# A change to a kernel

A Trainium2 kernel in raw Bass. Each change is traced through the code before it is run; then its result is given, and at the end why.

## The inputs

From the reference program:

~~~python
D_MODEL = 1024
BATCH = 1
SEQ = 256
DEPTH = 2
GRID_W = 64
HEAD_DIM = 64
EPS = 1e-6
ROPE_THETA = 10000.0
Q_BLOCK = 128
NEG_INF = -1e30
NA_HEADS = 4
NA_WIN_ROWS = 8
NA_WIN_COLS = 16
GQA_Q_HEADS = 6
GQA_KV_HEADS = 2
DIL_GROUPS = ((128, 1), (512, 4), (2048, 16))
DIL_HEADS_PER_GROUP = 2
DIL_HEADS = len(DIL_GROUPS) * DIL_HEADS_PER_GROUP
QA_W = NA_HEADS * HEAD_DIM
QB_W = GQA_Q_HEADS * HEAD_DIM
QC_W = DIL_HEADS * HEAD_DIM
KA_W = NA_HEADS * HEAD_DIM
KB_W = GQA_KV_HEADS * HEAD_DIM
KC_W = DIL_HEADS * HEAD_DIM
Q_W = QA_W + QB_W + QC_W
KV_W = KA_W + KB_W + KC_W
N_BRANCHES = 3
GATE_W = N_BRANCHES * D_MODEL
IN_W = Q_W + 2 * KV_W + GATE_W
BR_A = NA_HEADS * HEAD_DIM
BR_B = GQA_Q_HEADS * HEAD_DIM
BR_C = DIL_HEADS_PER_GROUP * HEAD_DIM
BRANCH_W = BR_A + BR_B + BR_C
FFN_DIM = 2816
N_EXPERTS = 8
TOP_K = 2
EXPERT_DIM = 3584
kernel_name = 'hybrid_gated_mixer_encoder'
_drawn_inputs = setup_inputs
def setup_inputs(seed: int = 0) -> dict:
    key = jax.random.key(seed)
    ks = jax.random.split(key, 12)
    n_dense = (DEPTH + 1) // 2
    n_moe = DEPTH // 2
    f32 = jnp.float32
    nrm = jax.random.normal
    x = nrm(ks[0], (BATCH, SEQ, D_MODEL), f32)
    norm_gains = 1.0 + 0.1 * nrm(ks[1], (DEPTH, 2, D_MODEL), f32)
    w_in = nrm(ks[2], (DEPTH, D_MODEL, IN_W), f32) * D_MODEL ** -0.5
    qk_gains = 1.0 + 0.1 * nrm(ks[3], (DEPTH, 3, 2, HEAD_DIM), f32)
    na_rpb = 0.1 * nrm(ks[4], (DEPTH, NA_HEADS, 2 * NA_WIN_ROWS - 1, 2 * NA_WIN_COLS - 1), f32)
    branch_scale = jnp.concatenate([
        jnp.full((BR_A,), BR_A ** -0.5, f32),
        jnp.full((BR_B,), BR_B ** -0.5, f32),
        jnp.full((BR_C,), BR_C ** -0.5, f32)])
    w_branch = nrm(ks[5], (DEPTH, BRANCH_W, D_MODEL), f32) * branch_scale[None, :, None]
    w_out = nrm(ks[6], (DEPTH, D_MODEL, D_MODEL), f32) * D_MODEL ** -0.5
    ffn_w_gu = nrm(ks[7], (n_dense, D_MODEL, 2 * FFN_DIM), f32) * D_MODEL ** -0.5
    ffn_w_down = nrm(ks[8], (n_dense, FFN_DIM, D_MODEL), f32) * FFN_DIM ** -0.5
    moe_router = nrm(ks[9], (n_moe, D_MODEL, N_EXPERTS), f32) * D_MODEL ** -0.5
    moe_w_gu = nrm(ks[10], (n_moe, N_EXPERTS, D_MODEL, 2 * EXPERT_DIM), f32) * D_MODEL ** -0.5
    moe_w_down = nrm(ks[11], (n_moe, N_EXPERTS, EXPERT_DIM, D_MODEL), f32) * EXPERT_DIM ** -0.5
    return {'x': x, 'norm_gains': norm_gains, 'w_in': w_in, 'qk_gains': qk_gains,
            'na_rpb': na_rpb, 'w_branch': w_branch, 'w_out': w_out,
            'ffn_w_gu': ffn_w_gu, 'ffn_w_down': ffn_w_down, 'moe_router': moe_router,
            'moe_w_gu': moe_w_gu, 'moe_w_down': moe_w_down}
def setup_inputs(seed=0):
    import zlib
    import numpy as np
    out = dict(_drawn_inputs(seed))
    spreads = {}
    factors = {}
    for name, (base, spread) in spreads.items():
        noise = np.random.default_rng([zlib.crc32(name.encode()), seed]).standard_normal(out[name].shape)
        drawn = base * np.exp(spread * noise) if base else spread * noise
        out[name] = __import__('jax').numpy.asarray(drawn.astype(out[name].dtype))
    for name, factor in factors.items():
        out[name] = (out[name] * factor).astype(out[name].dtype)
    return out
~~~

## The kernel

This version passes the check below. Parts that the changes do not touch are left out, as marked.

~~~python
from contextlib import ExitStack
import numpy as np
import concourse.bass as bass
from concourse import mybir
F32 = mybir.dt.float32
F32R = mybir.dt.float32r
I32 = mybir.dt.int32
ALU = mybir.AluOpType
ACT = mybir.ActivationFunctionType
AX_X = mybir.AxisListType.X
P = 128
SEQ, D_MODEL, DEPTH = 256, 1024, 2
BLOCKS = SEQ // P
DC = D_MODEL // P
HEAD = 64
GRID_W = 64
# ... lines 17 to 20 left out
NA_HEADS, NA_WIN_ROWS, NA_WIN_COLS = 4, 8, 16
RPB_ROWS, RPB_COLS = 2 * NA_WIN_ROWS - 1, 2 * NA_WIN_COLS - 1
GQA_Q, GQA_KV = 6, 2
GQA_REP = GQA_Q // GQA_KV
DIL_GROUPS = ((128, 1), (512, 4), (2048, 16))
DIL_PER_GROUP = 2
DIL_HEADS = len(DIL_GROUPS) * DIL_PER_GROUP
Q_HEADS = NA_HEADS + GQA_Q + DIL_HEADS
K_HEADS = NA_HEADS + GQA_KV + DIL_HEADS
QK_HEADS = Q_HEADS + K_HEADS
# ... lines 31 to 33 left out
GATE_W = 3 * D_MODEL
BRANCH_W = (NA_HEADS + GQA_Q + DIL_PER_GROUP) * HEAD
OC = BRANCH_W // P
FFN = 2816
EXPERTS, EXPERT_DIM = 8, 3584
# ... lines 39 to 41 left out
COLS = 512
QKV_TILES = 2 * QKV_W // COLS
GATE_TILES = GATE_W // 256
BRANCH_TILES = D_MODEL // 256
OUT_TILES = DC // 2
# ... lines 47 to 57 left out
C_IDENT = 0
# ... lines 59 to 68 left out
def softmax_units():
    v0 = 0
    units = []
    for c in range(DIL_PER_GROUP):
        tiles = [((NA_HEADS + GQA_Q) // 2 + g, Q_HEADS // 2 + (NA_HEADS + GQA_KV) // 2 + g, c)
                 for g in range(len(DIL_GROUPS))]
        vcols = [v0 + (NA_HEADS + GQA_KV + g * DIL_PER_GROUP + c) * HEAD for g in range(len(DIL_GROUPS))]
# ... lines 76 to 78 left out
    for j in range(GQA_REP):
        for kv in range(GQA_KV):
            units.append(([(NA_HEADS // 2 + j, (Q_HEADS + NA_HEADS) // 2, kv)],
                          [v0 + (NA_HEADS + kv) * HEAD],
                          (NA_HEADS + kv * GQA_REP + j) * HEAD, "B"))
    return units
UNITS = softmax_units()
NU = len(UNITS)
# ... lines 87 to 94 stand in the diff
        tiles += [("qkv", layer, n) for n in range(QKV_TILES)]
        tiles += [("gate", layer, n) for n in range(GATE_TILES)]
        for n in range(BRANCH_TILES):
            tiles.append(("branch", layer, n))
# ... lines 99 to 115 left out
DENSE = dense_tiles()
MOE = moe_tiles()
ND = len(DENSE)
PLACE = {t: n for n, t in enumerate(DENSE)}
WIDTH = [OC * 256 if kind == "branch" else TILE for kind, _, _ in DENSE] + [TILE] * len(MOE)
# ... lines 121 to 126 stand in the diff
    dense_loads += [0] * (MOE_RING - DENSE_RING)
    with ExitStack() as ctx:
# ... lines 129 to 134 left out
        def sem(name):
            return ctx.enter_context(nc.semaphore(name))
        bank = [ctx.enter_context(nc.psum_tensor(f"bank{i}", [P, 512], F32)) for i in range(8)]
# ... lines 138 to 160 left out
        with ExitStack() as early:
# ... lines 162 to 167 left out
            prob_area = sb("prob_area", BLOCKS * 3 * SEQ, F32, early)
# ... lines 169 to 174 left out
        raw_slot = [raw[:, :] for raw, _ in slots]
        lo_slot = [lo[:, :] for _, lo in slots]
        hi_slot = [w_hi[:, s * TILE:(s + 1) * TILE] for s in range(HI_RING)]
        v_sb = v_area[:, :].rearrange("p (b n) -> p b n", b=BLOCKS)
        gatesT = gate_area[:, :].rearrange("p (i t) -> p i t", t=SEQ)
# ... lines 180 to 186 stand in the diff
        oT = pair(b_hi, b_lo, OC * SEQ, SEQ)
        mergedT = pair(a_hi, a_lo, DC * SEQ, SEQ)
        ffn_actT = [v.rearrange("p (s j) t -> p s j t", s=2) for v in pair(a_hi, a_lo, 4 * SEQ, SEQ)]
        pickedT = pair(a_hi, a_lo, DC * SLOTS, SLOTS)
        actT = [v.rearrange("p (f j) t -> p f j t", f=2) for v in pair(b_hi, b_lo, 2 * JB * SLOTS, SLOTS)]
        qkT = qkT_area[:, :].rearrange("p (c t) -> p c t", t=SEQ)
# ... lines 193 to 195 left out
        gate_yc = [a[:, 2 * SEQ:3 * SEQ] for a in (score_area, prob_area)]
        gate_yab = [a[:, 3 * SEQ:4 * SEQ] for a in (score_area, prob_area)]
        gate_sum = [a[:, 4 * SEQ:5 * SEQ] for a in (score_area, prob_area)]
        rope_a, rope_b = prob_area[:, :], probT_area[:, :]
        probT = probT_area[:, :].rearrange("p (c t) -> p c t", t=SEQ)
# ... lines 201 to 208 left out
        rsum = exp_rsum[:, :].rearrange("p (u b) -> p u b", b=BLOCKS)
        ident = cst[:, C_IDENT:C_IDENT + P]
# ... lines 211 to 231 left out
            return route[:, i * BLOCKS * EXPERTS:(i + 1) * BLOCKS * EXPERTS].rearrange("p (b e) -> p b e", b=BLOCKS)
        lg, eq, cand, is_first, lg2, is_second, sel, gate, rank, gate_t, rank_t = [route_tile(i) for i in range(11)]
# ... lines 234 to 240 stand in the diff
        slot_landed = [sem(f"slot{i}_landed") for i in range(MOE_RING)]
        hi_ready = sem("hi_ready")
        lo_ready = sem("lo_ready")
        w_used = sem("w_used")
        gainT_done, gainT_ready = sem("gainT_done"), sem("gainT_ready")
        sumsq_done, rstd_ready = sem("sumsq_done"), sem("rstd_ready")
        h_ready, xT_done = sem("h_ready"), sem("xT_done")
        hT_hi_ready, hT_ready = sem("hT_hi_ready"), sem("hT_ready")
        qkv_done, square_done, ss_done, qkv_copied = sem("qkv_done"), sem("square_done"), sem("ss_done"), sem("qkv_copied")
# ... lines 250 to 263 stand in the diff
            sem("logits_done"), sem("gap_ready"), sem("gap_exp"), sem("sel_ready"), sem("rank_done"), sem("most_ready"))
        choose_ready, weigh_ready, picked_done, picked_ready = (
            sem("weigh_ready"), sem("choose_ready"), sem("picked_done"), sem("picked_ready"))
        picked_hi, act_hi = sem("picked_hi"), sem("act_hi")
        gain_row_loaded, h_scaled = sem("gain_row_loaded"), sem("h_scaled")
        banks_read = sem("banks_read")
        placeT_done, placeT_ready = sem("placeT_done"), sem("placeT_ready")
        silu_done, act_ready, actT_done, actT_ready = sem("silu_done"), sem("act_ready"), sem("actT_done"), sem("actT_ready")
        y_hi_ready, y_ready, scattered = sem("y_hi_ready"), sem("y_ready"), sem("scattered")
        dve_step = sem("dve_step")
        pool_step = sem("pool_step")
        expert_rank = sem("expert_rank")
        x_final, stored = sem("x_final"), sem("stored")
        block = ctx.enter_context(nc.Block())
        OVER = ROUNDS > 1
        def used(layer, kind, i):
            return PLACE[(kind, layer, i)] + 1
        def moe_used(item, j):
# ... lines 282 to 287 stand in the diff
            act.wait_ge(*landed)
            if free is not None:
                act.wait_ge(w_used, free)
            nc.scalar.copy(hi_slot[n % HI_RING][:, 0:WIDTH[n]], raw[:, 0:WIDTH[n]]).then_inc(hi_ready, 1)
        def split_lo(eng, n, slot, hi_count):
            eng.wait_ge(hi_ready, hi_count)
            raw, hi, lo = [v[:, 0:WIDTH[n]] for v in (raw_slot[slot], hi_slot[n % HI_RING], lo_slot[slot])]
            eng.tensor_tensor(lo, raw, hi, ALU.subtract).then_inc(lo_ready, 1)
        class Splitter:
            def __init__(self, eng, part):
                self.eng, self.part, self.next, self.next_moe = eng, part, 0, 0
            def dense(self, upto):
                for n in range(self.next, min(upto, ND)):
                    slot = n % DENSE_RING
                    if self.part == "hi":
                        split_hi(self.eng, n, (slot_landed[slot], 16 * (n // DENSE_RING + 1)), raw_slot[slot],
                                 n - HI_RING + 1 if n >= HI_RING else None)
                    else:
                        split_lo(self.eng, n, slot, n + 1)
                    self.next = n + 1
            def moe(self, item, upto):
                for j in range(self.next_moe, min(upto, MOE_TILES)):
                    n, slot = ND + j, moe_slot(j)
                    if self.part == "hi":
                        count = item * (16 * MOE_TILES // MOE_RING) + 16 * (dense_loads[slot] + j // MOE_RING + 1)
                        split_hi(self.eng, n, (slot_landed[slot], count), raw_slot[slot],
                                 item * MOE_TILES + (n - HI_RING + 1))
                    else:
                        split_lo(self.eng, n, slot, item * MOE_TILES + (n + 1))
                    self.next_moe = j + 1
                if upto >= MOE_TILES:
                    self.next_moe = 0
# ... lines 320 to 335 left out
        def _(sp):
            def source(kind, layer, n):
                def rows(w):
                    return w.rearrange("(c p) n -> p c n", p=P)
                if kind == "qkv":
                    col = n // 2 * COLS
# ... lines 342 to 344 left out
                if kind == "branch":
                    return rows(w_branch[layer])[:, :, n * 256:(n + 1) * 256]
                if kind == "out":
                    return rows(w_out[layer])[:, 2 * n:2 * n + 2, :]
                if kind == "d":
                    return rows(ffn_w_down[layer])[:, 2 * n:2 * n + 2, :]
# ... lines 351 to 357 stand in the diff
            for n, tile in enumerate(DENSE):
                if n == 2:
                    sp.dma_start(qk_gain[:, :], qk_gains.rearrange("l a b d -> l (a b d)")[0].partition_broadcast(P))\
                        .then_inc(qk_gain_loaded, 16)
                    sp.dma_start(attn_cst[:, :], constants[:, C_BAND:]).then_inc(cst_loaded, 16)
                    sp.dma_start(cst[:, C_TRI:], constants[:, C_TRI:C_BAND]).then_inc(cst_loaded, 16)
                    sp.dma_start(router, moe_router[0].rearrange("(c p) e -> p c e", p=P)).then_inc(router_loaded, 16)
                src = source(*tile)
                dst = raw_slot[n % DENSE_RING][:, 0:int(np.prod(src.shape[1:]))]
                if n >= DENSE_RING:
                    sp.wait_ge(w_used, n - DENSE_RING + 1)
                sp.dma_start(dst.rearrange("p (c n) -> p c n", c=src.shape[1]), src)\
                    .then_inc(slot_landed[n % DENSE_RING], 16)
            def load_tile(j, e):
# ... lines 372 to 375 left out
                else:
                    col = f * COLS + (EXPERT_DIM if kind == "u" else 0)
# ... lines 378 to 382 left out
            def load_first(before, e):
                for j in range(MOE_RING):
                    sp.wait_ge(w_used, moe_used(before, MOE_TILES - MOE_RING + j))
                    load_tile(j, e)
            def load_rest(item, e):
                for j in range(MOE_RING, MOE_TILES):
                    sp.wait_ge(w_used, moe_used(item, j - MOE_RING))
# ... lines 390 to 395 left out
            sp.wait_ge(merged_ready, DEPTH * DC)
            for j in range(MOE_RING - DENSE_RING):
                load_tile(j, 0)
            for j in range(DENSE_RING):
                sp.wait_ge(w_used, ND - DENSE_RING + j + 1)
                load_tile(MOE_RING - DENSE_RING + j, 0)
            load_round(0)
            if OVER:
                sp.wait_ge(most_ready, 1)
# ... lines 405 to 413 left out
        def _(pool):
            steps = [0]
            def own(ins):
                steps[0] += 1
                ins.then_inc(pool_step, 1)
                pool.wait_ge(pool_step, steps[0])
# ... lines 420 to 433 left out
            def norm_power(k):
                for b in range(BLOCKS):
                    col = slice(b, b + 1)
# ... lines 437 to 445 left out
            def rope_tables(layer):
                pool.wait_ge(qk_gain_loaded, 16 * (layer + 1))
                if layer == 0:
                    pool.wait_ge(cst_loaded, 2 * 16)
# ... lines 450 to 468 left out
            def bias_mask(layer):
                pool.wait_ge(bias_loaded, 16 * BLOCKS * 2 * NA_HEADS * (layer + 1))
                v = bias_sb[:, :].rearrange("p (n c) -> p n c", c=GRID_W)
                nc.gpsimd.tensor_tensor(v, v, colmask.unsqueeze(1).broadcast_to([P, v.shape[1], GRID_W]),
                                        ALU.add).then_inc(bias_ready, 1)
            for layer in range(DEPTH):
                first = PLACE[("qkv", layer, 0)]
# ... lines 476 to 488 left out
            for b in range(BLOCKS):
                nc.gpsimd.tensor_tensor(h[:, b, :], h[:, b, :], gain_row, ALU.mult).then_inc(h_scaled, 1)
        @block.scalar
        def _(act):
            for_gain = qk_gains.rearrange("l a b d -> l (a b d)")
            split = Splitter(act, "hi")
# ... lines 495 to 501 stand in the diff
                    nc.scalar.activation(h[:, b, :], x[:, b, :], ACT.Square,
                                         accum_out=sumsq[:, b:b + 1]).then_inc(sumsq_done, 1)
# ... lines 504 to 513 left out
            def qkv_out(layer):
                for i in range(QKV_TILES):
                    n, b = i // 2, i % 2
                    last_tile = used(layer, "qkv", 2 * n + 1)
# ... lines 518 to 529 left out
                    if 0 < width < COLS:
                        nc.scalar.copy(qk_sb[:, b, n * COLS:QK_W], bank[i % 4][:, 0:width])
                        nc.scalar.copy(v_sb[:, b, 0:COLS - width], bank[i % 4][:, width:]).then_inc(qkv_copied, 1)
                    elif width:
                        nc.scalar.copy(qk_sb[:, b, n * COLS:(n + 1) * COLS], bank[i % 4][:, :]).then_inc(qkv_copied, 1)
# ... lines 535 to 537 left out
            def gate_out(layer, p):
                last_tile = used(layer, "gate", p)
                split.dense(last_tile + 2)
                act.wait_ge(w_used, last_tile)
                nc.scalar.copy(gatesT[:, 2 * p:2 * p + 2, :].rearrange("p i t -> p (i t)"),
                               bank[4 + p % 2][:, :]).then_inc(gate_copied, 1)
            def exponents(layer, u):
                tiles, _, _, kind = UNITS[u]
                act.wait_ge(max_ready, NU * layer + u + 1)
# ... lines 547 to 556 left out
                last.then_inc(exp_done, 1)
            def probT_out(layer, u):
                for g in range(len(UNITS[u][0])):
                    s = SCORE_TILES.index((u, g))
                    act.wait_ge(probT_done, NS * layer + s + 1)
                    if g == 0 and NU * layer + u:
# ... lines 563 to 574 stand in the diff
                    act.wait_ge(tab_ready, layer + 1)
                    act.wait_ge(qk_ready, 4 * (layer + 1))
                    act.dma_start(qk_gain[:, :], for_gain[layer + 1].partition_broadcast(P))\
# ... lines 578 to 601 stand in the diff
                    act.dma_start(gain_row, norm_gains[layer, 1].partition_broadcast(P)).then_inc(gain_row_loaded, 16)
                norm_squares(2 * layer + 1)
# ... lines 604 to 625 left out
            def expert(item, e, more):
                def act_hi_part(f):
# ... lines 628 to 630 left out
                    nc.scalar.copy(actT[0][:, f % 2].rearrange("p j t -> p (j t)"), bank[6][:, :]).then_inc(act_hi, 1)
# ... lines 632 to 655 left out
        def _(dve):
            steps = [0]
            def own(ins):
                steps[0] += 1
                ins.then_inc(dve_step, 1)
                dve.wait_ge(dve_step, steps[0])
            def norm_apply(k):
                for b in range(BLOCKS):
                    dve.wait_ge(rstd_ready, BLOCKS * k + b + 1)
                    nc.vector.tensor_scalar(h[:, b, :], x[:, b, :], rstd[:, b:b + 1], None, ALU.mult).then_inc(h_ready, 1)
                if k == 0:
# ... lines 667 to 672 stand in the diff
                        out=hT[k % 2][1][:, c, :], in0=bank[4 + c % 4][:, c // 4 * SEQ:(c // 4 + 1) * SEQ],
                        scalar=gains[:, k, c:c + 1], in1=hT[k % 2][0][:, c, :], op0=ALU.mult, op1=ALU.subtract)
                    last.then_inc(hT_ready, 1)
            def head_sums(layer, i):
# ... lines 677 to 679 left out
                nc.vector.tensor_reduce(ss[:, b, 8 * n:8 * n + heads],
                                        square[i % 2][:, 0:heads * HEAD].rearrange("p (h d) -> p h d", d=HEAD),
                                        AX_X, ALU.add).then_inc(ss_done, 1)
# ... lines 683 to 702 left out
            def qk_norm_rope(layer, qk, splits_to):
                dve.wait_ge(head_rstd_ready, 2 * layer + qk + 1)
                dve.wait_ge(qkv_copied, QKV_TILES * layer + 4 * (qk + 1))
                if qk == 0:
                    dve.wait_ge(tab_ready, layer + 1)
                lo = 0 if qk == 0 else Q_HEADS
                na, nb, ncc = NA_HEADS, (GQA_Q if qk == 0 else GQA_KV), DIL_HEADS
                for b in range(BLOCKS):
                    if b:
                        split.dense(splits_to)
                    v = qk_sb[:, b, lo * HEAD:(lo + na + nb + ncc) * HEAD].rearrange("p (h d) -> p h d", d=HEAD)
                    own(nc.vector.tensor_tensor(v, v, hr[:, b, lo:lo + na + nb + ncc].unsqueeze(2)
                                                .broadcast_to([P, na + nb + ncc, HEAD]), ALU.mult))
                    nc.vector.tensor_tensor(v[:, 0:na, :], v[:, 0:na, :],
                                            qkg[:, 0, qk, :].unsqueeze(1).broadcast_to([P, na, HEAD]), ALU.mult)
                    own(rotate(v[:, na:na + nb, :], v[:, na:na + nb, :], qk, 2, b))
                    rotate(v[:, na + nb:, :], v[:, na + nb:, :], 2 + qk, 1, b).then_inc(qk_ready, 1)
                    dve.wait_ge(qk_ready, 4 * layer + 2 * qk + b + 1)
            def masked_scores(layer, u):
                tiles, _, _, kind = UNITS[u]
                n = len(tiles) * SEQ
                if kind != "B":
                    if NU * layer + u:
                        dve.wait_ge(exp_done, NU * layer + u)
# ... lines 727 to 749 left out
                else:
                    s = SCORE_TILES.index((u, 0))
                    dve.wait_ge(score_done, NS * layer + s + 1)
# ... lines 753 to 770 stand in the diff
                    dve.wait_ge(w_used, used(layer, "branch", m // 2))
                dve.wait_ge(sigmoid_done, k + 1)
                if m >= 2:
                    dve.wait_ge(merged_ready, k - 1)
                ab, c, s = bank[4 + 2 * (m % 2)], bank[5 + 2 * (m % 2)], m % 2
                nc.vector.tensor_tensor(gate_y[s], ab[:, :].rearrange("p (b t) -> p b t", b=2),
                                        gatesT[:, m:2 * DC:DC, :], ALU.mult)
# ... lines 778 to 786 stand in the diff
                nc.vector.tensor_copy(router_hi[:, :], router_sb[:, :]).then_inc(router_hi_ready, 1)
                dve.wait_ge(router_hi_ready, 1)
                nc.vector.tensor_tensor(router_lo[:, :], router_sb[:, :], router_hi[:, :], ALU.subtract).then_inc(router_ready, 1)
            def add_residual(k, last_tile):
                for i in range(4):
# ... lines 792 to 795 left out
                    v = x[:, i // 2, (i % 2) * 512:(i % 2 + 1) * 512]
                    nc.vector.tensor_tensor(v, v, bank[i][:, :], ALU.add).then_inc(x_ready, 1)
# ... lines 798 to 830 stand in the diff
                norm_apply(2 * layer + 1)
                if layer % 2 == 0:
                    for s in range(FFN_STEPS):
                        up_tile = used(layer // 2, "u", s)
# ... lines 835 to 840 left out
                        if s >= 2:
                            dve.wait_ge(w_used, used(layer // 2, "d", s - 2))
                        hi, lo = [v[:, s % 2].rearrange("p j t -> p (j t)") for v in ffn_actT]
                        own(nc.vector.tensor_copy(hi, ffn_act[s % 2]))
                        nc.vector.tensor_tensor(lo, ffn_act[s % 2], hi, ALU.subtract).then_inc(ffn_act_ready, 1)
# ... lines 846 to 851 left out
            def greatest(logits, value, index, onehot):
                own(nc.vector.tensor_reduce(value, logits, AX_X, ALU.max))
                own(nc.vector.tensor_tensor(eq, logits, spread(value), ALU.is_ge))
                own(nc.vector.scalar_tensor_tensor(out=cand, in0=eq, scalar=-float(EXPERTS),
                                                   in1=iota8.unsqueeze(1).broadcast_to([P, BLOCKS, EXPERTS]),
# ... lines 857 to 862 stand in the diff
            own(nc.vector.tensor_copy(lg, bank[0][:, SEQ:SEQ + BLOCKS * EXPERTS].rearrange("p (b e) -> p b e", b=BLOCKS)))
            greatest(lg, v0, i0, is_first)
            own(nc.vector.scalar_tensor_tensor(out=lg2, in0=is_first, scalar=-3e38, in1=lg, op0=ALU.mult, op1=ALU.add))
# ... lines 866 to 872 stand in the diff
            own(nc.vector.tensor_tensor(w1, ex, w0, ALU.mult))
            own(nc.vector.tensor_tensor(is_first, is_first, spread(w0), ALU.mult))
            own(nc.vector.tensor_tensor(is_second, is_second, spread(w1), ALU.mult))
            own(nc.vector.tensor_tensor(gate, is_first, is_second, ALU.add))
# ... lines 877 to 879 left out
            nc.vector.tensor_copy(gate_x, gate.rearrange("p b e -> p e b")).then_inc(banks_read, 4)
# ... lines 881 to 888 left out
            def weigh_tokens(item, e):
                dve.wait_ge(choose_ready, item + 1)
                nc.vector.tensor_tensor(weigh, choose, over_slots(gate_x[:, e, :]), ALU.mult).then_inc(weigh_ready, 1)
            def picked_lo_part(item):
                for g in range(2):
                    hi, lo = [v[:, 4 * g:4 * g + 4, :].rearrange("p c t -> p (c t)") for v in pickedT]
                    dve.wait_ge(picked_hi, item * 2 + (g + 1))
                    nc.vector.tensor_tensor(lo, bank[4 + g][:, :], hi, ALU.subtract).then_inc(picked_ready, 1)
# ... lines 897 to 902 left out
            def expert(item, e, more):
                def act_product(f):
# ... lines 905 to 908 left out
                    nc.vector.tensor_tensor(moe_act[f % 2], moe_act[f % 2], bank[3][:, :], ALU.mult).then_inc(act_ready, 1)
                def act_split(f):
# ... lines 911 to 914 left out
                    nc.vector.tensor_tensor(lo, bank[6][:, :], hi, ALU.subtract).then_inc(actT_ready, 1)
                def add_rows(first, end):
                    for i in range(first, end):
                        dve.wait_ge(scattered, item * 4 + (i + 1))
                        v = x[:, i // 2, (i % 2) * 512:(i % 2 + 1) * 512]
                        nc.vector.tensor_tensor(v, v, bank[SCATTER_BANKS[i]][:, :], ALU.add).then_inc(banks_read, 1)
# ... lines 921 to 938 left out
                for g in range(2):
                    col = slice(g * 512, (g + 1) * 512)
# ... lines 941 to 949 left out
            def next_round(r):
                nc.vector.tensor_scalar(rank_t, rank_t, -float(SLOTS), None, ALU.add).then_inc(expert_rank, 1)
# ... lines 952 to 955 left out
        def _(pe):
# ... lines 957 to 971 left out
            def norm_transposes(k):
                if k == 0:
                    pe.wait_ge(ident_loaded, 16)
                    pe.wait_ge(gains_loaded, 16)
                    rows = 2 * DEPTH * DC
                    nc.tensor.transpose(bank[0][:, 0:rows], gain_rows[0:rows, :], ident[0:rows, 0:rows]).then_inc(gainT_done, 1)
# ... lines 978 to 984 left out
            def project(out_ap, lhs, rhs, n):
                for c in range(n):
                    last = nc.tensor.matmul(out_ap, lhs(c), rhs(c), start=(c == 0), stop=(c == n - 1))
                return last
            def scores(layer, u):
                for g, (qc, kc, half) in enumerate(UNITS[u][0]):
                    s = SCORE_TILES.index((u, g))
                    if s >= 3:
                        pu, pg = SCORE_TILES[s - 3]
                        if UNITS[pu][3] == "B":
                            pe.wait_ge(exp_done, NU * layer + pu + 1)
                        else:
                            pe.wait_ge(score_masked, len(MASKED_TILES) * layer + MASKED_TILES.index(s - 3) + 1)
                    rows = slice(half * HEAD, (half + 1) * HEAD)
                    for b in range(BLOCKS):
                        last = nc.tensor.matmul(bank[s % 3][:, b * SEQ:(b + 1) * SEQ], qkT[rows, qc, b * P:(b + 1) * P],
                                                qkT[rows, kc, :], start=True, stop=True)
                    last.then_inc(score_done, 1)
# ... lines 1003 to 1009 stand in the diff
                        pe.wait_ge(probT_ready, NS * layer + s - 1)
                    for kc in range(2):
                        for b in range(BLOCKS):
                            col = b * n + g * SEQ + kc * P
                            last = nc.tensor.transpose(bank[6 + s % 2][:, kc * SEQ + b * P:kc * SEQ + (b + 1) * P],
                                                       prob_area[:, col:col + P], ident)
                    last.then_inc(probT_done, 1)
            def values(layer, u):
# ... lines 1018 to 1029 stand in the diff
                    for half in range(2):
                        w = dense_tile("qkv", layer, 2 * n + half, 4)
                        for b in range(BLOCKS):
# ... lines 1033 to 1035 left out
                            for c in range(4):
                                rows = 4 * half + c
                                tok = slice(b * P, (b + 1) * P)
                                if n == 0 and b == 0:
                                    pe.wait_ge(hT_ready, DC * 2 * layer + rows + 1)
# ... lines 1041 to 1046 left out
                def gates(i):
                    p, j = i // 2, i % 2
                    if j == 0:
                        gate_w[0] = dense_tile("gate", layer, p, DC)
                        if p >= 2:
                            pe.wait_ge(gate_copied, GATE_PAIRS * layer + p - 1)
                    w = gate_w[0]
                    for c in range(DC):
                        last = product(bank[4 + p % 2][:, j * SEQ:(j + 1) * SEQ],
                                       (w[0][:, c, j * P:(j + 1) * P], w[1][:, c, j * P:(j + 1) * P]),
                                       (x_hi[:, c, :], x_lo[:, c, :]), c == 0, c == DC - 1)
                    if j:
# ... lines 1059 to 1099 stand in the diff
                    for j in range(2):
                        m = 2 * n + j
                        if m >= 2:
                            pe.wait_ge(y_read, DC * layer + m - 1)
# ... lines 1104 to 1108 left out
                        last.then_inc(w_used if j else y_done, 1)
                def project_out(n):
                    w = dense_tile("out", layer, n, 2)
                    pe.wait_ge(merged_ready, DC * layer + 2 * n + 2)
# ... lines 1113 to 1118 left out
            def rows_product(actT, w, chunks, first, last):
                for i in range(4):
                    tok, col = slice(i // 2 * P, (i // 2 + 1) * P), slice(i % 2 * 512, (i % 2 + 1) * 512)
# ... lines 1122 to 1187 left out
            def expert(item, e, more):
                def up(kind, f):
                    for half in range(2):
# ... lines 1191 to 1200 left out
                        for c in range(4):
                            rows = 4 * half + c
# ... lines 1203 to 1254 left out
def constant_table():
# ... lines 1256 to 1276 left out
    for b in range(BLOCKS):
        pos = b * P + p
        row, col, line = angles(pos // GRID_W, HEAD // 2), angles(pos % GRID_W, HEAD // 2), angles(pos, HEAD)
# ... lines 1280 to 1306 left out
~~~

## The check

Each version is built for the chip and then run in the instruction-level simulator with its race detector on. The run must end, and the outputs must be finite and agree with the reference within bounds. A version can fail by a data race, a semaphore race, a deadlock, NaN or inf, wrong values, a read of memory that it has not written, or a refusal by the build. The simulator fills memory that was never written with NaN and refuses most reads of bytes that still belong to an earlier tile. The race detector takes semaphore waits and drains, with what follows from them, as order. Queue order serves between TensorE's matmuls and transposes, except in the row-tile case below; on another engine it does not order a compute instruction's write after an earlier compute instruction's read, whatever the distance. It also counts as data races, when nothing orders them, two engines on one PSUM bank and 32-partition quadrant, reads included; two matmuls from different row tiles of one tiling mode into one bank and quadrant; and two Pool instructions in which different Q7 cores both read or both write the same 16 partitions, the cores being counted from each operand's start partition. A wait on an engine's compute instruction covers its earlier compute instructions. Most reads of SBUF or PSUM bytes last written under another tensor's name are refused, padding included.

## Change 1, to the kernel above

~~~diff
--- before.py
+++ after.py
@@ -87,8 +87,11 @@
 SCORE_TILES = [(u, g) for u, unit in enumerate(UNITS) for g in range(len(unit[0]))]
 NS = len(SCORE_TILES)
 MASKED_TILES = [i for i, (u, g) in enumerate(SCORE_TILES) if UNITS[u][3] != "B"]
+QKT_PAIRS = QK_HEADS // 4
 GATE_PAIRS = GATE_W // (2 * P)
 EARLY_PAIRS = 2
+GATE_CHUNKS = [3, 3, 2, 2, 2] + [1] * (NU + 1 - 5)
+GATE_AT = [range(2 * EARLY_PAIRS + sum(GATE_CHUNKS[:u]), 2 * EARLY_PAIRS + sum(GATE_CHUNKS[:u + 1])) for u in range(NU + 1)]
 def dense_tiles():
     tiles = []
     for layer in range(DEPTH):
@@ -121,6 +124,7 @@
 MOE_PLACE = {t: j for j, t in enumerate(MOE)}
 def build(nc, x_in, norm_gains, w_in, qk_gains, na_rpb, w_branch, w_out, ffn_w_gu, ffn_w_down,
           moe_router, moe_w_gu, moe_w_down, constants, out):
+    assert GATE_AT[-1].stop == 2 * GATE_PAIRS
     assert ND % HI_RING == 0 and MOE_TILES % HI_RING == 0 and MOE_TILES % MOE_RING == 0 and MOE_TILES % 2 == 0
     slot_order = list(range(DENSE_RING, MOE_RING)) + [(ND + j) % DENSE_RING for j in range(DENSE_RING)]
     dense_loads = [len([n for n in range(ND) if n % DENSE_RING == s]) for s in range(DENSE_RING)]
@@ -180,7 +184,6 @@
         qk_sb = gate_area[:, 3 * DC * SEQ - BLOCKS * QK_W:].rearrange("p (b n) -> p b n", b=BLOCKS)
         x = x_sb[:, :].rearrange("p (b n) -> p b n", b=BLOCKS)
         h = h_sb[:, :].rearrange("p (b n) -> p b n", b=BLOCKS)
-        o = h
         def pair(hi, lo, n, inner):
             return [v[:, 0:n].rearrange("p (c t) -> p c t", t=inner) for v in (hi, lo)]
         hT = [pair(a_hi, a_lo, DC * SEQ, SEQ), pair(b_hi, b_lo, DC * SEQ, SEQ)]
@@ -234,7 +237,7 @@
         rank_x, gate_x = [v.rearrange("p b e -> p (b e)").rearrange("p (e b) -> p e b", b=BLOCKS) for v in (rank_t, gate_t)]
         def pick_tile(i):
             return pick[:, i * BLOCKS:(i + 1) * BLOCKS]
-        x_loaded, ident_loaded, gains_loaded, cst_loaded = sem("x_loaded"), sem("ident_loaded"), sem("gains_loaded"), sem("cst_loaded")
+        x_loaded, ident_loaded, gains_loaded, cst_loaded = [sem(f"x_block{b}_loaded") for b in range(BLOCKS)], sem("ident_loaded"), sem("gains_loaded"), sem("cst_loaded")
         router_loaded, router_hi_ready, router_ready = sem("router_loaded"), sem("router_hi_ready"), sem("router_ready")
         logitsT_done, logitsT_ready = sem("logitsT_done"), sem("logitsT_ready")
         qk_gain_loaded, bias_loaded = sem("qk_gain_loaded"), sem("bias_loaded")
@@ -250,14 +253,15 @@
         head_rstd_ready = sem("head_rstd_ready")
         tab_ready, bias_ready = sem("tab_ready"), sem("bias_ready")
         qk_ready = sem("qk_ready")
-        qkT_done, qkT_ready = sem("qkT_done"), sem("qkT_ready")
+        qkT_done = sem("qkT_done")
+        qkT_ready = [sem("qkT_even_ready"), sem("qkT_odd_ready")]
         gate_copied = sem("gate_copied")
         score_done, score_masked = sem("score_done"), sem("score_masked")
         max_ready, exp_done = sem("max_ready"), sem("exp_done")
         probT_done, probT_ready = sem("probT_done"), sem("probT_ready")
-        pv_done, rsum_ready, o_ready = sem("pv_done"), sem("rsum_ready"), sem("o_ready")
-        oT_done, oT_hi_ready, oT_ready = sem("oT_done"), sem("oT_hi_ready"), sem("oT_ready")
-        sigmoid_done, y_done, y_read, merged_ready = sem("sigmoid_done"), sem("y_done"), sem("y_read"), sem("merged_ready")
+        prob_ready, pv_done, oT_hi_ready, oT_ready = sem("prob_ready"), sem("pv_done"), sem("oT_hi_ready"), sem("oT_ready")
+        sigmoid_done, y_done, y_read = sem("sigmoid_done"), sem("y_done"), sem("y_read")
+        merged_sum, merged_hi_ready, merged_ready = sem("merged_sum"), sem("merged_hi_ready"), sem("merged_ready")
         residual_done, x_ready = sem("residual_done"), sem("x_ready")
         ffn_silu_done, ffn_act_ready = sem("ffn_silu_done"), sem("ffn_act_ready")
         logits_done, gap_ready, gap_exp, sel_ready, rank_done, most_ready = (
@@ -282,6 +286,9 @@
             return item * MOE_TILES + (ND + j + 1)
         def ffn_bank(s, g):
             return bank[g] if s == 0 else bank[4 + 2 * (s % 2) + g]
+        def o_place(u):
+            col = UNITS[u][2]
+            return slice(col % P, col % P + HEAD), col // P
         def moe_slot(j):
             return slot_order[j % MOE_RING]
         def split_hi(act, n, landed, raw, free):
@@ -351,7 +358,7 @@
                 col = n * FFN_COLS + (FFN if kind == "u" else 0)
                 return rows(ffn_w_gu[layer])[:, :, col:col + FFN_COLS]
             for b in range(BLOCKS):
-                sp.dma_start(x[:, b, :], x_in[b * P:(b + 1) * P, :]).then_inc(x_loaded, 16)
+                sp.dma_start(x[:, b, :], x_in[b * P:(b + 1) * P, :]).then_inc(x_loaded[b], 16)
             sp.dma_start(cst[:, C_IDENT:C_TRI], constants[:, C_IDENT:C_TRI]).then_inc(ident_loaded, 16)
             sp.dma_start(gain_rows[0:2 * DEPTH * DC, :], norm_gains.rearrange("l k (c p) -> (l k c) p", p=P))\
                 .then_inc(gains_loaded, 16)
@@ -495,7 +502,7 @@
             def norm_squares(k):
                 for b in range(BLOCKS):
                     if k == 0:
-                        act.wait_ge(x_loaded, 16 * (b + 1))
+                        act.wait_ge(x_loaded[b], 16)
                     if k:
                         act.wait_ge(x_ready, 4 * (k - 1) + 2 * (b + 1))
                         act.wait_ge(rstd_ready, BLOCKS * k)
@@ -563,12 +570,22 @@
                         act.wait_ge(pv_done, NU * layer + u)
                     nc.scalar.copy(probT[:, 2 * g:2 * g + 2, :].rearrange("p c t -> p (c t)"),
                                    bank[6 + s % 2][:, :]).then_inc(probT_ready, 1)
+            def oT_hi_part(layer, u):
+                rows, chunk = o_place(u)
+                act.wait_ge(pv_done, NU * layer + u + 1)
+                nc.scalar.copy(oT[0][rows, chunk, :], bank[3][rows, 0:SEQ]).then_inc(oT_hi_ready, 1)
             def sigmoid(layer, m):
                 v = gatesT[:, m:3 * DC:DC, :]
                 nc.scalar.activation(v, v, ACT.Sigmoid).then_inc(sigmoid_done, 1)
+            def merged_hi_part(layer, m):
+                act.wait_ge(merged_sum, DC * layer + m + 1)
+                nc.scalar.copy(mergedT[0][:, m, :], gate_sum[m % 2]).then_inc(merged_hi_ready, 1)
             for layer in range(DEPTH):
-                split.dense(PLACE[("qkv", layer, 0)] + 2)
+                if layer:
+                    split.dense(PLACE[("qkv", layer, 0)] + 2)
                 norm_squares(2 * layer)
+                if layer == 0:
+                    split.dense(1)
                 hT_hi(2 * layer)
                 qkv_out(layer)
                 if layer + 1 < DEPTH:
@@ -578,24 +595,32 @@
                         .then_inc(qk_gain_loaded, 16)
                 for p in range(EARLY_PAIRS):
                     gate_out(layer, p)
+                for g in range(1, QKT_PAIRS, 2):
+                    act.wait_ge(qkT_done, QKT_PAIRS * layer + g + 1)
+                    nc.scalar.copy(qkT[:, 2 * g:2 * g + 2, :].rearrange("p c t -> p (c t)"),
+                                   bank[6 + g % 2][:, :]).then_inc(qkT_ready[1], 1)
                 for u in range(NU + 1):
                     if u:
                         probT_out(layer, u - 1)
                     if u < NU:
                         exponents(layer, u)
-                    if EARLY_PAIRS + u < GATE_PAIRS:
-                        gate_out(layer, EARLY_PAIRS + u)
+                    split.dense(used(layer, "gate", GATE_AT[u][-1] // 2) + 2)
+                    if u:
+                        oT_hi_part(layer, u - 1)
+                    for i in GATE_AT[u]:
+                        if i % 2:
+                            gate_out(layer, i // 2)
                 act.wait_ge(gate_copied, GATE_PAIRS * (layer + 1))
                 for m in range(2):
                     sigmoid(layer, m)
-                for g in range(OC // 2):
-                    act.wait_ge(oT_done, OC // 2 * layer + g + 1)
-                    nc.scalar.copy(oT[0][:, 2 * g:2 * g + 2, :].rearrange("p c t -> p (c t)"),
-                                   bank[6 + g % 2][:, :]).then_inc(oT_hi_ready, 1)
                 for m in range(2, DC):
                     if m % 2 == 0:
                         split.dense(used(layer, "branch", m // 2 - 1) + 2)
                     sigmoid(layer, m)
+                    merged_hi_part(layer, m - 2)
+                split.dense(used(layer, "out", OUT_TILES - 1))
+                for m in range(DC - 2, DC):
+                    merged_hi_part(layer, m)
                 split.dense(used(layer, "out", OUT_TILES - 1) + 2)
                 if layer == DEPTH - 1:
                     act.wait_ge(merged_ready, DEPTH * DC)
@@ -667,6 +692,7 @@
                     dve.wait_ge(gainT_done, 1)
                     nc.vector.tensor_copy(gainT[:, :], bank[0][:, 0:2 * DEPTH * DC]).then_inc(gainT_ready, 1)
                     dve.wait_ge(gainT_ready, 1)
+                    split.dense(1)
                 for c in range(DC):
                     dve.wait_ge(hT_hi_ready, DC * k + c + 1)
                     last = nc.vector.scalar_tensor_tensor(
@@ -753,18 +779,21 @@
                     own(nc.vector.tensor_reduce(nmax[:, u, :], bank[s % 3][:, :].rearrange("p (b k) -> p b k", b=BLOCKS),
                                                 AX_X, ALU.max, negate=True))
                     nc.vector.tensor_scalar(nmax[:, u, :], nmax[:, u, :], SCALE, None, ALU.mult).then_inc(max_ready, 1)
-            def attention_out(layer, u):
+            def normalise(layer, u):
+                n = len(UNITS[u][0]) * SEQ
                 dve.wait_ge(exp_done, NU * layer + u + 1)
                 own(nc.vector.reciprocal(rsum[:, u, :], esum[:, u, :]))
-                dve.wait_ge(pv_done, NU * layer + u + 1)
-                col = UNITS[u][2]
                 for b in range(BLOCKS):
-                    last = nc.vector.tensor_scalar(o[:, b, col:col + HEAD], bank[3][:, b * HEAD:(b + 1) * HEAD],
-                                                   rsum[:, u, b:b + 1], None, ALU.mult)
-                last.then_inc(o_ready, 1)
+                    v = prob_area[:, b * n:(b + 1) * n]
+                    last = nc.vector.tensor_scalar(v, v, rsum[:, u, b:b + 1], None, ALU.mult)
+                last.then_inc(prob_ready, 1)
+            def oT_lo_part(layer, u):
+                rows, chunk = o_place(u)
+                dve.wait_ge(oT_hi_ready, NU * layer + u + 1)
+                nc.vector.tensor_tensor(oT[1][rows, chunk, :], bank[3][rows, 0:SEQ], oT[0][rows, chunk, :],
+                                        ALU.subtract).then_inc(oT_ready, 1)
             def merge(layer, m):
                 k = DC * layer + m
-                split.dense(used(layer, "branch", m // 2) + 2)
                 if m % 2 == 0:
                     dve.wait_ge(y_done, DC // 2 * layer + m // 2 + 1)
                 else:
@@ -778,9 +807,10 @@
                 nc.vector.tensor_tensor(gate_yc[s], c[:, 0:SEQ], gatesT[:, 2 * DC + m, :], ALU.mult).then_inc(y_read, 1)
                 dve.wait_ge(y_read, k + 1)
                 own(nc.vector.tensor_tensor(gate_yab[s], gate_y[s][:, 0, :], gate_y[s][:, 1, :], ALU.add))
-                own(nc.vector.tensor_tensor(gate_sum[s], gate_yab[s], gate_yc[s], ALU.add))
-                own(nc.vector.tensor_copy(mergedT[0][:, m, :], gate_sum[s]))
-                nc.vector.tensor_tensor(mergedT[1][:, m, :], gate_sum[s], mergedT[0][:, m, :], ALU.subtract)\
+                nc.vector.tensor_tensor(gate_sum[s], gate_yab[s], gate_yc[s], ALU.add).then_inc(merged_sum, 1)
+            def merged_lo_part(layer, m):
+                dve.wait_ge(merged_hi_ready, DC * layer + m + 1)
+                nc.vector.tensor_tensor(mergedT[1][:, m, :], gate_sum[m % 2], mergedT[0][:, m, :], ALU.subtract)\
                     .then_inc(merged_ready, 1)
             def split_router():
                 dve.wait_ge(router_loaded, 16)
@@ -798,33 +828,34 @@
             split = Splitter(dve, "lo")
             for layer in range(DEPTH):
                 first = PLACE[("qkv", layer, 0)]
-                split.dense(first + 2)
+                if layer:
+                    split.dense(first + 2)
                 norm_apply(2 * layer)
                 for i in range(8):
                     split.dense(used(layer, "qkv", i // 2 * 2 + 1) + 2)
                     head_sums(layer, i)
                     if i == 5:
-                        qk_norm_rope(layer, 0, used(layer, "qkv", 6) + 1)
+                        qk_norm_rope(layer, 0, used(layer, "qkv", 7) + 1)
                 split.dense(used(layer, "qkv", QKV_TILES - 1) + 2)
                 qk_norm_rope(layer, 1, used(layer, "gate", 0) + 1)
-                split.dense(used(layer, "gate", EARLY_PAIRS - 1) + 2)
-                for g in range(QK_HEADS // 4):
-                    dve.wait_ge(qkT_done, QK_HEADS // 4 * layer + g + 1)
+                split.dense(used(layer, "gate", EARLY_PAIRS - 1))
+                for g in range(0, QKT_PAIRS, 2):
+                    dve.wait_ge(qkT_done, QKT_PAIRS * layer + g + 1)
                     nc.vector.tensor_copy(qkT[:, 2 * g:2 * g + 2, :].rearrange("p c t -> p (c t)"),
-                                          bank[6 + g % 2][:, :]).then_inc(qkT_ready, 1)
+                                          bank[6 + g % 2][:, :]).then_inc(qkT_ready[0], 1)
                 for u in range(NU + 1):
                     if u < NU:
                         masked_scores(layer, u)
+                        normalise(layer, u)
+                    split.dense(used(layer, "gate", GATE_AT[u][-1] // 2) + 2)
                     if u:
-                        attention_out(layer, u - 1)
-                    split.dense(min(used(layer, "gate", 0) + EARLY_PAIRS + u, used(layer, "gate", GATE_TILES - 1)) + 2)
-                for g in range(OC // 2):
-                    dve.wait_ge(oT_hi_ready, OC // 2 * layer + g + 1)
-                    nc.vector.tensor_tensor(oT[1][:, 2 * g:2 * g + 2, :].rearrange("p c t -> p (c t)"), bank[6 + g % 2][:, :],
-                                            oT[0][:, 2 * g:2 * g + 2, :].rearrange("p c t -> p (c t)"),
-                                            ALU.subtract).then_inc(oT_ready, 1)
-                for m in range(DC):
+                        oT_lo_part(layer, u - 1)
+                for m in range(0, DC, 2):
+                    split.dense(used(layer, "branch", m // 2) + 2)
                     merge(layer, m)
+                    merge(layer, m + 1)
+                    merged_lo_part(layer, m)
+                    merged_lo_part(layer, m + 1)
                 last_tile = used(layer, "out", OUT_TILES - 1)
                 split.dense(last_tile + 2)
                 add_residual(2 * layer, last_tile)
@@ -857,6 +888,7 @@
                                                    op0=ALU.mult, op1=ALU.add))
                 own(nc.vector.tensor_reduce(index, cand, AX_X, ALU.min))
                 own(nc.vector.tensor_tensor(onehot, cand, spread(index), ALU.is_equal))
+            split.moe(0, 1)
             dve.wait_ge(logitsT_done, 1)
             nc.vector.tensor_copy(logitsT, bank[0][0:EXPERTS, 0:SEQ]).then_inc(logitsT_ready, 1)
             dve.wait_ge(logits_done, 1)
@@ -866,7 +898,6 @@
             greatest(lg2, v1, i1, is_second)
             nc.vector.tensor_tensor(gap, v1, v0, ALU.subtract).then_inc(gap_ready, 1)
             nc.vector.tensor_tensor(sel, is_first, is_second, ALU.add).then_inc(sel_ready, 1)
-            split.moe(0, 2)
             dve.wait_ge(gap_exp, 1)
             own(nc.vector.tensor_scalar(den, ex, 1.0, None, ALU.add))
             own(nc.vector.reciprocal(w0, den))
@@ -1003,7 +1034,7 @@
             def prob_transposes(layer, u):
                 tiles = UNITS[u][0]
                 n = len(tiles) * SEQ
-                pe.wait_ge(exp_done, NU * layer + u + 1)
+                pe.wait_ge(prob_ready, NU * layer + u + 1)
                 for g in range(len(tiles)):
                     s = SCORE_TILES.index((u, g))
                     if s >= 2:
@@ -1018,12 +1049,11 @@
                 vcols = UNITS[u][1]
                 pe.wait_ge(probT_ready, NS * layer + SCORE_TILES.index((u, len(vcols) - 1)) + 1)
                 if NU * layer + u:
-                    pe.wait_ge(o_ready, NU * layer + u)
-                for b in range(BLOCKS):
-                    last = project(bank[3][:, b * HEAD:(b + 1) * HEAD],
-                                   lambda c: probT[:, c, b * P:(b + 1) * P],
-                                   lambda c: v_sb[:, c % 2, vcols[c // 2]:vcols[c // 2] + HEAD], 2 * len(vcols))
-                last.then_inc(pv_done, 1)
+                    pe.wait_ge(oT_ready, NU * layer + u)
+                rows, _ = o_place(u)
+                project(bank[3][rows, 0:SEQ],
+                        lambda c: v_sb[:, c % 2, vcols[c // 2]:vcols[c // 2] + HEAD],
+                        lambda c: probT[:, c, :], 2 * len(vcols)).then_inc(pv_done, 1)
             def attention(layer):
                 x_hi, x_lo = hT[0]
                 for n in range(QKV_TILES // 2):
@@ -1059,41 +1089,32 @@
                         last.then_inc(w_used, 1)
                 for i in range(2 * EARLY_PAIRS):
                     gates(i)
-                for g in range(QK_HEADS // 4):
+                copied = [(QKT_PAIRS + 1) // 2 * layer, QKT_PAIRS // 2 * layer]
+                for g in range(QKT_PAIRS):
                     if g == 0:
                         pe.wait_ge(qk_ready, 4 * layer + 4)
                     if g >= 2:
-                        pe.wait_ge(qkT_ready, QK_HEADS // 4 * layer + g - 1)
+                        pe.wait_ge(qkT_ready[g % 2], copied[g % 2] + g // 2)
                     for c in range(2):
                         for b in range(BLOCKS):
                             last = nc.tensor.transpose(bank[6 + g % 2][:, c * SEQ + b * P:c * SEQ + (b + 1) * P],
                                                        qk_sb[:, b, (2 * g + c) * P:(2 * g + c + 1) * P], ident)
                     last.then_inc(qkT_done, 1)
-                pe.wait_ge(qkT_ready, QK_HEADS // 4 * (layer + 1))
+                pe.wait_ge(qkT_ready[0], (QKT_PAIRS + 1) // 2 * (layer + 1))
+                pe.wait_ge(qkT_ready[1], QKT_PAIRS // 2 * (layer + 1))
                 pe.wait_ge(qkv_copied, QKV_TILES * (layer + 1))
                 for u in range(NU + 1):
-                    pair = EARLY_PAIRS + u
                     if u:
                         prob_transposes(layer, u - 1)
                     if u < NU:
                         scores(layer, u)
-                    if pair < GATE_PAIRS:
-                        gates(2 * pair)
+                    gates(GATE_AT[u][0])
                     if u:
                         values(layer, u - 1)
-                    if pair < GATE_PAIRS:
-                        gates(2 * pair + 1)
-                pe.wait_ge(o_ready, NU * (layer + 1))
+                    for i in GATE_AT[u][1:]:
+                        gates(i)
                 pe.wait_ge(gate_copied, GATE_PAIRS * (layer + 1))
-                for g in range(OC // 2):
-                    if g >= 2:
-                        pe.wait_ge(oT_ready, OC // 2 * layer + g - 1)
-                    for c in range(2):
-                        for b in range(BLOCKS):
-                            last = nc.tensor.transpose(bank[6 + g % 2][:, c * SEQ + b * P:c * SEQ + (b + 1) * P],
-                                                       o[:, b, (2 * g + c) * P:(2 * g + c + 1) * P], ident)
-                    last.then_inc(oT_done, 1)
-                pe.wait_ge(oT_ready, OC // 2 * (layer + 1))
+                pe.wait_ge(oT_ready, NU * (layer + 1))
                 chunks = ((0, 2), (2, 5), (5, 6))
                 def branch(n):
                     w = dense_tile("branch", layer, n, OC)
~~~

### Trace

1. Hunks in order.
 - Constants: `QKT_PAIRS`, `GATE_CHUNKS`, `GATE_AT`, and an assert on them.
 - `o = h` is removed.
 - `x_loaded` becomes one semaphore per block.
 - `qkT_ready` splits into even and odd. `prob_ready`, `merged_sum` and `merged_hi_ready` are added. `rsum_ready`, `o_ready` and `oT_done` go.
 - `o_place` is added.
 - ACT: `oT_hi_part` (bank 3 to `oT[0]`), `merged_hi_part`, odd qkT copies from bank 7, later weight splits in layer 0, new gate order.
 - DVE: `normalise` scales `prob_area` in place. `oT_lo_part` and `merged_lo_part` are added, split points move, and `split.moe(0, 1)` moves earlier.
 - PE: `values` now writes `bank[3][rows, 0:SEQ]`, gates follow `GATE_AT`, and the oT transposes go.

2. Constants. `NU` = 2 + 4 + 6 = 12. The chunks sum to 12 + 8 = 20, plus 4 gives 24 = 2*12, so the assert holds. The ranges are 4-6, 7-9, 10-11, 12-13, 14-15, then 16 to 23 singly. None is empty, so `GATE_AT[u][-1]` is valid.

3. Ring size. One layer has 10 qkv, 12 gate, 4 branch and 4 out tiles. With 33 FFN tiles, ND = 60 + 33 = 93. `ND % HI_RING == 0` together with `MOE_TILES % HI_RING == 0` (42) points to 3. A hi split of tile n then needs w_used >= n-2.

4. Could the larger gate prefetch deadlock? At step u both splitters go through gate P+2, with P = `GATE_AT[u][-1]//2`, which needs `gates(2P-1)` finished.
 - u=0: P=3, so `gates(5)`. PE issues scores(0), then gates 4 and 5. Gate 2 hi came from early `gate_out(0)`. Gate 2 lo comes after `normalise(0)`, which needs only exp(0), issued by ACT before its split. DVE delivers lo 2 and 3 before blocking on hi 5.
 - u=1: P=4 needs `gates(7)`, which is first in the step, before `values(0)`. `gates(8)` needs gate_copied >= 3, given by `gate_out(2)` at ACT step 0.
 - u=2: P=5 needs `gates(9)` from step 1. `gates(10)` needs gate_copied 4, from `gate_out(3)` at step 1.
 - u=5: P=8 needs `gates(15)` from step 4.
 - u=11: P=11 needs `gates(21)` from step 10.
 - u=12: `gates(23)` precedes `values(11)`, and ACT then runs oT_hi(11) and gate_out(11).
 No cycle here.

5. Does removing the +2 from the early DVE split starve `gates(0..3)`? `qk_norm_rope(..., used(gate,0)+1)` already splits through gate 1, and that is all four calls need. In the first rope, `used(qkv,7)+1` adds tile 8, whose hi needs tile 5 used. Tiles through 7 have lo from `split.dense` at i=5, so PE reaches it. ACT's split lines in `qkv_out` are left out.

6. qkT. There are 7 pairs, four even on DVE from bank 6 and three odd on ACT from bank 7. PE waits at g=2 for even >= 1, at g=3 for odd >= 1, and at g=6 for even >= 3. The final waits are 4(L+1) and 3(L+1), and `copied` for layer 1 is [4, 3]. Each semaphore has one incrementing engine, and the two engines read different banks. It closes.

7. `normalise` in place. ACT writes `prob_area`, and DVE waits `exp_done`. `own` covers rsum before its use as a pointer scalar, which the Trainium skill's Vector page says needs a semaphore. PE waits `prob_ready`. `exponents(u+1)` follows `probT_out(u)`, which waited `probT_done`, so the next write is after PE's read. The slices b*n to (b+1)*n match PE's `b * n + g * SEQ`. Scaling rows before the product equals scaling afterwards.

8. `values`. lhsT is v_sb [128 keys, 64], rhs is probT [128 keys, 256 queries], and the output is [64, 256] at partition 0 or 64. Chunk c = 2g + key block matches `c % 2` and `c // 2`. The output start is a legal column tile by the Trainium skill's TensorE page (0/32/64/96). `start` clears bits only in the quadrants written. Is a float32r operand involved? `prob_area` is F32, while the dtypes of probT_area and v_area are left out, so nothing there shows a refusal.

9. Bank 3. PE writes, ACT copies after `pv_done`, and DVE subtracts after `oT_hi_ready`. The next `values(u)` waits `oT_ready` >= 12L+u, so the bank is never shared. Each UNITS column gives one of 12 halves: 0-255 A, 256-639 B, 640-767 C. All 6 chunks are written before PE's `oT_ready` >= 12(L+1).

10. `oT` is now written during attention in b_hi/b_lo. Attention reads `hT[0]` in a_hi/a_lo. In layer 1 the FFN reads of `hT[1]` precede on PE, and `pv_done` carries that. Without `o`, `h` is rewritten only after `x_ready`, later than PE's transposes.

11. Gate outputs against `qk_sb`. It starts at column 6144-3584 = 2560, the start of pair 5. `gate_out(5)` runs at u=2, after exp(0), whose scores follow the qk transposes and their `qkT_ready` waits. It closes.

12. Merge. Could the ACT and DVE hand-off cycle? DVE m=0: merge 0 and 1 need sigmoids 0 and 1, already issued, then lo(0) and lo(1) need ACT's hi at m=2,3. DVE m=2 has sigmoid 3 (m=2) and 4 (m=3) by then. The tile order after branch is left out, so both orders are tried.
 - Interleaved b0,b1,o0,b2,o1,b3,o2,o3: DVE m=4 needs hi of b3, so o0 used, so merged_ready 2, already given. DVE m=6 needs hi of o3, so o1 used, so merged_ready 4, given at m=2. ACT does that split before `merged_hi_part(6)`.
 - Sequential order: hi of o3 needs o0 used, which needs merged_ready 2.
 Neither cycles.

13. `gate_sum[s]`: merge(m) for m>=2 waits merged_ready >= k-1, so lo(m-2), which followed hi(m-2). DVE's read of its own sum is ordered through `merged_sum` and `merged_hi_ready`. `mergedT` hi in a_hi is written after `y_done`, past PE's gate reads.

14. Layer 0 start. ACT squares, then splits tile 0, then hT_hi. DVE splits tile 0 inside `norm_apply`, waiting hi_ready 1, which depends only on loads. `split` is bound before the call. `x_loaded[b]` reaches 16 from one DMA each.

15. `split.moe(0, 1)` now precedes the logits. It waits hi_ready >= 94, and if ACT made that split only after `gap_exp`, DVE would hang. ACT's lines there are left out. The hi needs w_used 91, which no logits step gates, and the load needs only merged_ready 16. No printed line puts it late. The removed `split.moe(0, 2)` remainder resumes from `next_moe`.

16. Weighing. No printed line yields a fault. The riskiest new access is bank 3 shared among PE, ACT and DVE, closed by `pe.wait_ge(oT_ready, NU * layer + u)`. What remains open is the unseen ACT split before the router and the operand dtype of `values`. The forecast is a pass.

Verdict before the run: it passes the check (chance of passing: 82 in 100).

### Result

The version passed the check.

## Why change 1 passed

A near version failed with a semaphore race:

~~~text
SemaphoreRace: Activation (I-1261) waits for semaphore $100 x_loaded >= 16, which can be met by SP (I-52) (incremented it to 16) and also by SP (I-53) (incremented it to 32): on hardware the wait may pass after either.
~~~

From that version to this one:

~~~diff
--- before.py
+++ after.py
@@ -238,5 +238,5 @@
         def pick_tile(i):
             return pick[:, i * BLOCKS:(i + 1) * BLOCKS]
-        x_loaded, ident_loaded, gains_loaded, cst_loaded = sem("x_loaded"), sem("ident_loaded"), sem("gains_loaded"), sem("cst_loaded")
+        x_loaded, ident_loaded, gains_loaded, cst_loaded = [sem(f"x_block{b}_loaded") for b in range(BLOCKS)], sem("ident_loaded"), sem("gains_loaded"), sem("cst_loaded")
         router_loaded, router_hi_ready, router_ready = sem("router_loaded"), sem("router_hi_ready"), sem("router_ready")
         logitsT_done, logitsT_ready = sem("logitsT_done"), sem("logitsT_ready")
@@ -359,5 +359,5 @@
                 return rows(ffn_w_gu[layer])[:, :, col:col + FFN_COLS]
             for b in range(BLOCKS):
-                sp.dma_start(x[:, b, :], x_in[b * P:(b + 1) * P, :]).then_inc(x_loaded, 16)
+                sp.dma_start(x[:, b, :], x_in[b * P:(b + 1) * P, :]).then_inc(x_loaded[b], 16)
             sp.dma_start(cst[:, C_IDENT:C_TRI], constants[:, C_IDENT:C_TRI]).then_inc(ident_loaded, 16)
             sp.dma_start(gain_rows[0:2 * DEPTH * DC, :], norm_gains.rearrange("l k (c p) -> (l k c) p", p=P))\
@@ -503,5 +503,5 @@
                 for b in range(BLOCKS):
                     if k == 0:
-                        act.wait_ge(x_loaded, 16 * (b + 1))
+                        act.wait_ge(x_loaded[b], 16)
                     if k:
                         act.wait_ge(x_ready, 4 * (k - 1) + 2 * (b + 1))
~~~

The place most easily broken is the layer 0 start on ACT. The old kernel ran `split.dense(PLACE[("qkv", layer, 0)] + 2)` before `norm_squares`, so ACT first waited on `slot_landed` for two weight loads that SP issued after both x loads. `x_loaded` was then likely already 32 for the detector.

The change puts that split behind `if layer:` and `norm_squares` first, which removes this cover. With one shared counter, the near version's wait for 16 can be met by SP (I-52) or SP (I-53), as the message says.

Now `.then_inc(x_loaded[b], 16)` and `act.wait_ge(x_loaded[b], 16)` give each block a semaphore with one DMA, so 16 has only one meaning.

The deciding rule comes from the message. The Trainium skill's DMA page agrees: two DMAs in flight that share a semaphore can fill each other's count, so block 0 could be read before it has fully landed. That page also says completion is not FIFO per issuing engine. No chip run was made of any version.

The trace in hindsight. The forecast was right. Step 14 decided the tested place: "`x_loaded[b]` reaches 16 from one DMA each". It did not say that moving the ACT split removed the earlier cover, and step 16 ranked bank 3 as the riskiest access instead.

Steps 3, 12 and 15 leaned on left-out lines: the ring size, the order of branch and out tiles, and ACT's first MoE split. The pass settles the doubts of steps 8 and 15 for the simulator: the build accepted the operands of `values`, and `split.moe(0, 1)` did not hang.

To carry over. When a change moves or removes a wait that stood before a wait on a semaphore shared by several DMAs, check whether the count could be met by more than one of them without it; one semaphore per DMA in flight closes the question.
